# A change to a kernel

A Trainium2 kernel in raw Bass. Each change is traced through the code before it is run; then its result is given, and at the end why.

## The inputs

From the reference program:

~~~python
D_MODEL = 1024
BATCH = 1
SEQ = 512
DEPTH = 2
HEAD_DIM = 64
FOX_HEADS = 8
RET_HEADS = 8
FOX_WIDTH = FOX_HEADS * HEAD_DIM
RET_WIDTH = RET_HEADS * HEAD_DIM
EVEN_MIX_WIDTH = FOX_WIDTH + RET_WIDTH
FOX_Q_BLOCK = 128
RET_CHUNK = 128
EVEN_SIZES = (FOX_WIDTH, FOX_WIDTH, FOX_WIDTH, FOX_HEADS, RET_WIDTH, RET_WIDTH, RET_WIDTH, EVEN_MIX_WIDTH)
EVEN_IN = sum(EVEN_SIZES)
EVEN_SPLITS = tuple(int(v) for v in np.cumsum(EVEN_SIZES)[:-1])
NSA_HEADS = 16
NSA_KV_GROUPS = 4
NSA_HEADS_PER_GROUP = NSA_HEADS // NSA_KV_GROUPS
NSA_WIDTH = NSA_HEADS * HEAD_DIM
NSA_KV_WIDTH = NSA_KV_GROUPS * HEAD_DIM
N_BRANCH = 3
CMP_BLOCK = 32
CMP_STRIDE = 16
CMP_HIDDEN = 256
SLC_BLOCK = 64
SLC_TOPK = 16
WINDOW = 512
NSA_Q_BLOCK = 64
ODD_SIZES = (NSA_WIDTH,) + (NSA_KV_WIDTH,) * 6 + (NSA_HEADS * N_BRANCH, NSA_WIDTH)
ODD_IN = sum(ODD_SIZES)
ODD_SPLITS = tuple(int(v) for v in np.cumsum(ODD_SIZES)[:-1])
RMS_EPS = 1e-6
GN_EPS = 1e-5
NEG = -1e30
FORCE_BONUS = 1e6
def setup_inputs(seed=0):
    out = dict(first_inputs(seed))
    for name, value in second_inputs(seed + 1).items():
        if name != "x":
            out[name + "_2"] = value
    return out
def setup_inputs(seed=0):
    import zlib
    import numpy as np
    out = dict(_drawn_inputs(seed))
    spreads = {}
    factors = {'even_b_f': 3.383,
     'odd_b_gate': 4.829,
     'odd_pe_k': 8.0,
     'odd_pe_v': 2.674,
     'norm_mix_2': 3.634,
     'norm_mem_2': 23.878,
     'norm_ffn_2': 12.174,
     'hg_out_gain_2': 21.301,
     'sa_q_gain_2': 134.562,
     'sa_k_gain_2': 113.313,
     'mem_q_gain_2': 8.0,
     'mem_k_gain_2': 25.074}
    for name, (base, spread) in spreads.items():
        noise = np.random.default_rng([zlib.crc32(name.encode()), seed]).standard_normal(out[name].shape)
        drawn = base * np.exp(spread * noise) if base else spread * noise
        out[name] = __import__('jax').numpy.asarray(drawn.astype(out[name].dtype))
    for name, factor in factors.items():
        out[name] = (out[name] * factor).astype(out[name].dtype)
    return out
~~~

## The kernel

This version passes the check below. Parts that the changes do not touch are left out, as marked.

~~~python
from contextlib import ExitStack
import numpy as np
import concourse.bass as bass
from concourse import mybir
f32 = mybir.dt.float32
f32r = mybir.dt.float32r
bf16 = mybir.dt.bfloat16
u32 = mybir.dt.uint32
ALU = mybir.AluOpType
ACT = mybir.ActivationFunctionType
AX = mybir.AxisListType
P = 128
T = 512
NT = T // P
D = 1024
# ... lines 16 to 22 left out
RMS_EPS = 1e-6
# ... lines 24 to 26 left out
HALVES = [64, 32, 16, 8, 4, 2, 1]
# ... lines 28 to 42 left out
FOX_UNITS, ODD_UNITS, MEM_UNITS, SA_UNITS = 16, 64, 8, 8
SEC_FIRST = FOX_UNITS + ODD_UNITS
# ... lines 45 to 61 left out
def step_width(s):
    return 2 * P if SEC_FIRST <= s < SEC_FIRST + MEM_UNITS else P * step_tile(s) + P
def rows_of(h):
    return slice(HD * h, HD * h + HD)
def program(nc, w, c, out):
    ctx = ExitStack()
    with ctx:
        def sb(on, name, shape, dt=f32):
            return on.enter_context(nc.sbuf_tensor(name, shape, dt))
        made = {}
        def sem(name):
            if name not in made:
                made[name] = ctx.enter_context(nc.semaphore(name))
            return made[name]
        lay_x = ExitStack()
        G_E = sb(lay_x, "hg_decay", [P, 2, 4, T])
        lay_x.close()
        X = sb(ctx, "x_tokens", [P, NT, D])
# ... lines 80 to 109 left out
        SS = sb(ctx, "mean_squares", [P, 64])
        RS = sb(ctx, "rstd", [P, 64])
# ... lines 112 to 114 left out
        PSUM = sb(ctx, "pair_sums", [P, 4, 8])
# ... lines 116 to 124 left out
        H = sb(lay_h, "h_tokens", [P, NT, D])
# ... lines 126 to 204 left out
        G_F = sb(lay_g, "hg_q_f", [P, 8, T])
        G_N = sb(lay_g, "hg_i_g", [P, NT, D])
        G_B = sb(lay_g, "hg_cumsum", [P, 4, T])
# ... lines 208 to 215 left out
        G_S = sb(lay_g, "hg_state", [P, 4, 3, P])
# ... lines 217 to 219 left out
        lay.close()
        lay = ExitStack()
        sb(lay, "ring_first", [P, NT * D])
        ov = ExitStack()
        A_P = sb(ov, "pair_probs", [P, 2, 2, T])
        A_PT = sb(ov, "pair_probs_t", [P, 2, 2, T])
        F_Q = [sb(ov, f"fox_q_{part}", [P, 2, T], f32r) for part in ("high", "low")]
        F_K = [sb(ov, f"fox_k_{part}", [P, 2, T], f32r) for part in ("high", "low")]
        ov.close()
        ovo = ExitStack()
        sb(ovo, "pair_buffers", [P, 8 * T])
# ... lines 231 to 239 stand in the diff
        sb(ovh, "ring_second_stays", [P, 8 * T])
        SCO = sb(ovh, "index_scores", [P, 3, T])
        MX8 = sb(ovh, "max8", [P, 8])
        IWR = sb(ovh, "index_w_rows", [8, T])
        RL = sb(ovh, "index_relu", [P, 2, T])
        ovh.close()
        RD = H[:, 0:2, 0:T], H[:, 2:4, 0:T]
        ffn = ExitStack()
        sb(ffn, "ring_second_still_there", [P, 8 * T])
        FH = sb(ffn, "ffn_high", [P, NF, T], f32r)
        FLO = sb(ffn, "ffn_low", [P, NF, T], f32r)
# ... lines 251 to 253 left out
        PS = ctx.enter_context(nc.psum_tensor("psum", [P, 8, 512], f32))
# ... lines 255 to 280 left out
        def _(sp):
            def chunk(n, parts):
                if n >= R:
                    sp.wait_ge(split_ready, n - R + 1)
                for at, src in parts:
                    sp.dma_start(RAW[:, n % R, :, at:at + src.shape[1]],
# ... lines 287 to 291 left out
            def small(k, mat, a):
                if k:
                    sp.wait_ge(sem("small_done"), k)
                sp.dma_start(SMR[:, :, :], mat[:, a:a + SMALL].rearrange("(k p) n -> p k n", p=P)).then_inc(
# ... lines 296 to 298 left out
            sp.dma_start(ID[:, :], c["identity"]).then_inc(sem("identity"), 16)
            chunk(0, [(0, we[0:256, 0:512])])
            sp.dma_start(X[:, :, 0:512], x[:, :, 0:512]).then_inc(sem("x_loaded0"), 16)
            chunk(1, [(0, we[256:512, 0:512])])
            sp.dma_start(X[:, :, 512:D], x[:, :, 512:D]).then_inc(sem("x_loaded1"), 16)
            for r in range(2, R):
                chunk(r, [(0, we[256 * r:256 * r + 256, 0:512])])
            sp.dma_start(H[:, 0:2, :], w["mem_2"][0].rearrange("(t p) d -> p t d", p=P)).then_inc(sem("mem_loaded"), 16)
# ... lines 307 to 321 left out
            for i, name in enumerate(("odd_wk1", "odd_wv1")):
                load_block(CH[("odd_qa", "odd_qb")[i]], wo, [(0, 512 * i, 512)])
                for r in range(R):
                    n = CH[("cmp_k", "cmp_v")[i]] + r
                    sp.wait_ge(split_ready, n - R + 1)
                    sp.dma_start(RAW[:, n % R, :, :].rearrange("p a (b n) -> p (a b) n", b=2),
# ... lines 328 to 332 left out
            sp.wait_ge(sem("cmp_shifted"), NT)
            for i in range(4):
                for gp in (0, 2) if i % 2 == 0 else (0, 1):
                    q = SNAKE[i % 2][gp][1]
                    if i:
                        before = 3 - [one for _, one in SNAKE[(i - 1) % 2]][::-1].index(q)
                        sp.wait_ge(sem("pair_max"), 2 * (FOX_UNITS + 16 * (i - 1) + 4 * before + 4))
                    sp.dma_start(AB[q][:, :, :], c["alibi_causal"][:, 4 * i + 2 * q:4 * i + 2 * q + 2, :]).then_inc(
                        sem(f"alibi{q}"), 16)
            load_block(CH["odd_out"] + R, w["odd_w_out"][0], [(0, 512, 512)])
            w2 = w["w_in_2"][0]
            small(2, w2, 3328)
            load_block(CH["sa_i"], w2, [(0, 2816, 512)])
            for i in range(2):
                load_block(CH["hg_f"] + R * i, w2, [(0, 512 * i, 512)])
            sp.wait_ge(sem("x_scaled"), 1)
            sp.dma_start(SPILL[:, :, :], X[:, :, :]).then_inc(sem("x_spilled"), 16)
            load_block(CH["sa_n"], w2, [(0, 2048, 512)])
            load_block(CH["sa_n"] + R, w2, [(0, 2560, 256), (256, 3400, 256)])
            for i in range(2):
# ... lines 353 to 359 stand in the diff
                load_block(CH["ffn_in"] + R * i, w["w_ffn_in_2"][0], [(0, 256 * i, 256), (256, FF + 256 * i, 256)])
            for i in range(2):
                for r in range(OUT_CHUNKS):
                    chunk(CH["ffn_out"] + OUT_CHUNKS * i + r,
                          [(0, w["w_ffn_out_2"][0][256 * r:256 * r + 256, 512 * i:512 * i + 512])])
            o = out[0].rearrange("(t p) d -> p t d", p=P)
            sp.wait_ge(bank_free, 4 + OUT["ffn_out"] + 4)
            sp.dma_start(o[:, :, 0:512], X[:, :, 0:512]).then_inc(sem("stored"), 16)
            for t in range(NT):
                sp.wait_ge(bank_free, 4 + OUT["ffn_out"] + 4 + t + 1)
                sp.dma_start(o[:, t, 512:D], X[:, t, 512:D]).then_inc(sem("stored"), 16)
            sp.wait_ge(sem("stored"), 16 * 5)
        @block.gpsimd
        def _(pool):
# ... lines 374 to 395 left out
            def power(dst, src):
                return nc.gpsimd.tensor_tensor(dst, src, HALF[:, 0:src.shape[1]], ALU.pow)
            def rstd(use):
                u, nt = NORMS[use], 2 if use == "mem" else NT
                pool.wait_ge(mean_ready, u + 1)
                power(RN[:, u, 0:nt], RM[:, u, 0:nt]).then_inc(rstd_ready, 1)
# ... lines 402 to 444 left out
            def fox_gate(p):
                cols = slice(P * p, P * p + P)
                pool.wait_ge(sem("pair_done"), p + 1)
                nc.gpsimd.tensor_tensor(H[:, :, cols], H[:, :, cols], E_Z[:, :, cols], ALU.mult).then_inc(
# ... lines 449 to 453 left out
            def gn_rows(t):
                return H[:, t, 512:D].rearrange("p (h d) -> p h d", d=HD), slice(8 * t, 8 * t + 8)
            def gn_center(t):
                rows, stat = gn_rows(t)
                pool.wait_ge(sem("gn_mean"), t + 1)
                nc.gpsimd.tensor_tensor(rows, rows, SS[:, stat].unsqueeze(2).to_broadcast((P, 8, HD)),
                                        ALU.subtract).then_inc(sem("gn_centered"), 1)
            gn_center(0)
            for t in range(NT):
# ... lines 463 to 468 left out
                power(RS[:, stat], SS[:, stat])
                nc.gpsimd.drain()
                nc.gpsimd.tensor_tensor(rows, rows, RS[:, stat].unsqueeze(2).to_broadcast((P, 8, HD)), ALU.mult)
                nc.gpsimd.drain()
                nc.gpsimd.tensor_tensor(H[:, t, 512:D], H[:, t, 512:D], E_Z[:, t, 512:D], ALU.mult).then_inc(
# ... lines 474 to 477 left out
            load(BG[:, :], w["odd_b_gate"][0:1, :].to_broadcast((P, 48)), "odd_tables")
# ... lines 479 to 503 left out
            for p in range(16):
                i, gp = divmod(p, 4)
                tile = 2 * i + SNAKE[i % 2][gp][1]
                cols = H[:, :, P * tile:P * tile + P]
                four = cols.rearrange("p t (h d) -> p h t d", d=HD)
# ... lines 509 to 511 left out
                nc.gpsimd.tensor_tensor(four, four, O_T[:, p % 2], ALU.add).then_inc(sem("head_added"), 1)
                if gp >= 2:
                    nc.gpsimd.drain()
                    nc.gpsimd.tensor_tensor(cols, cols, O_Z[:, :, P * tile:P * tile + P], ALU.mult).then_inc(
# ... lines 516 to 520 left out
            load(FING[:, :], w["final_g"].rearrange("(o d) -> o d", o=1).to_broadcast((P, D)), "final_gain")
# ... lines 522 to 530 left out
            split_ahead("hg_f")
            pool.wait_ge(sem("index_relu"), 24)
            pool.wait_ge(sem("index_added"), 24)
            load(G_R[:, :], c["scan_reset"], "scan_reset")
            nc.gpsimd.memset(G_A[:, :, :, :], 0.0).then_inc(sem("hg_zero"), 1)
            split(CH["sa_n"] + R, 1)
            pool.wait_ge(sem("hg_cumsum"), 1)
            load(G_M[:, :, :], c["tree_masks"], "sec_tables")
            split(CH["sa_n"] + 2 * R, 1)
            split(CH["hg_n"] + R, 1, range(2))
            pool.wait_ge(sem("mean_sa"), 1)
# ... lines 542 to 550 stand in the diff
            for r in range(2):
                pool.wait_ge(high_ready, CH["ffn_out"] + 5 * R + r + 1)
                nc.gpsimd.tensor_tensor(WL[:, r], RAW[:, r], WH[:, r].bitcast(f32),
                                        ALU.subtract).then_inc(split_ready, 1)
        @block.scalar
        def _(act):
            def split(n0, blocks, slots=range(R)):
                def body(i):
                    for r in slots:
                        act.wait_ge(raw_ready[r], 32 * (n0 // R + i + 1))
                        act.wait_ge(chunk_done, n0 + R * i + r + 1)
# ... lines 562 to 572 left out
            def split_around_norm(name, use, gain):
# ... lines 574 to 578 left out
                for t in range(NT):
                    act.wait_ge(bank_free, 4 + OUT[name] + 4 + t + 1)
                    square(use, t, X[:, t, :], E_V[:, t, :])
# ... lines 582 to 586 left out
            def square(use, t, src, dst):
                nc.scalar.activation(dst, src, ACT.Square, accum_out=RM[:, NORMS[use], t:t + 1]).then_inc(
# ... lines 589 to 597 left out
            def pair_exp(s, first, last):
# ... lines 599 to 609 left out
                for h in range(2):
# ... lines 611 to 613 left out
                    nc.scalar.activation(A_P[:, s % 2, h, 0:n], PS[:, 2 * (s % 2) + h, 0:n], ACT.Exp,
                                         bias=PMAX[:, s % 4, h:h + 1],
                                         scale=-1.0 if FOX_UNITS <= s < SEC_FIRST else 1.0,
                                         accum_out=PSUM[:, p % 4, 4 * h + t:4 * h + t + 1]).then_inc(
# ... lines 618 to 636 left out
            def sa_squares(c):
# ... lines 638 to 641 left out
                for n in range(14 * c, 14 * c + 14):
                    src, t, a = heads[n]
                    dummy = G_S[:, n % 14 // 4, n % 4 // 2, HD * (n % 2):HD * (n % 2) + HD]
                    last = nc.scalar.activation(dummy, src[:, t, a:a + HD], ACT.Square,
                                                accum_out=SS[:, n:n + 1])
# ... lines 647 to 669 left out
            for t in range(NT):
                square("even", t, X[:, t, :], E_V[:, t, :])
            split(0, 1, range(3, 4))
            act.wait_ge(sem("mem_loaded"), 16)
            for t in range(2):
                square("mem", t, H[:, t, :], H[:, 2 + t, :])
# ... lines 676 to 680 left out
            nc.scalar.activation(FO[:, :], FO[:, :], ACT.Exp, scale=-1.0)
# ... lines 682 to 692 left out
            for p in range(4):
# ... lines 694 to 696 left out
                nc.scalar.activation(H[:, :, 512 + P * p:512 + P * p + P].rearrange("p t (h d) -> p h t d", d=HD),
                                     PS[:, 6 + p % 2, :].rearrange("p (h t d) -> p h t d", h=2, t=4),
                                     ACT.Copy).then_inc(sem("ret_taken"), 1)
            for s in range(FOX_UNITS + 2):
# ... lines 701 to 704 left out
                if t == 3 and p < NT:
                    act.wait_ge(sem("gn_centered"), p + 1)
                    nc.scalar.activation(E_UT[:, 8 + p, :], H[:, p, 512:D], ACT.Square).then_inc(
# ... lines 708 to 728 left out
            def cmp_exp(t):
                act.wait_ge(sem("cmp_shifted"), t + 1)
                nc.scalar.activation(SC[:, t % 2], SC[:, t % 2], ACT.Exp).then_inc(sem("cmp_exp"), 1)
# ... lines 732 to 759 left out
            for s in range(ODD_UNITS + 2):
                pair_exp(FOX_UNITS + s, FOX_UNITS, SEC_FIRST)
                i, gp, t = s // 16, s // 4 % 4, s % 4
                if t == 3 and i < 3 and gp:
                    for n in ((), (0,), (1,), (2, 3))[gp]:
                        odd_high(i + 1, n, FOX_UNITS + s + 1)
            features("odd_y", None)
            split_around_norm("odd_out", "fin", G_SEC)
            small_split(2)
            split_ahead("sa_i")
            for n in range(2 * R):
                relus(n)
# ... lines 772 to 783 stand in the diff
                    nc.scalar.activation(G_B[:, :, :], G_B[:, :, :], ACT.Exp, scale=-1.0)
                    nc.scalar.drain()
                    nc.scalar.activation(G_B[:, :, :], G_B[:, :, :], ACT.Ln, bias=1.0).then_inc(sem("hg_ln"), 1)
                if n == 2:
                    act.wait_ge(sem("hg_logf"), 1)
                    nc.scalar.activation(G_F[:, 4:8, :], G_F[:, 4:8, :], ACT.Sigmoid, scale=-1.0)
                    nc.scalar.activation(G_F[:, 0:4, :], G_F[:, 0:4, :], ACT.Silu).then_inc(sem("hg_qk"), 1)
                if n >= 4 and n < 7:
# ... lines 792 to 797 stand in the diff
                if n in (0, 1):
                    sa_squares(2 + n)
                if n in (0, 1, 3, 4, 6, 7):
                    hg_exp(3 + (0, 1, 3, 4, 6, 7).index(n))
                if n in (5, 6):
                    for k in range(4 * n - 20, 4 * n - 16):
                        sa_feature(k)
            for i in range(2):
# ... lines 806 to 819 stand in the diff
                def high(r, i=i):
                    act.wait_ge(raw_ready[r], 32 * ((CH["ffn_in"] + R) // R + i + 1))
                    act.wait_ge(chunk_done, CH["ffn_in"] + R + R * i + r + 1)
                    nc.scalar.activation(WH[:, r], RAW[:, r], ACT.Copy).then_inc(high_ready, 1)
                for r in range(R - 1):
                    high(r)
                for j in range(2):
                    act.wait_ge(sem("ffn_gate"), 2 + 2 * i + j + 1)
                    nc.scalar.activation(FT[:, j, :], FT[:, j, :], ACT.Silu).then_inc(sem("ffn_silu"), 1)
                for j in range(2):
                    if j:
# ... lines 831 to 841 left out
        def _(dve):
            v = nc.vector
            dve.sem_inc(bank_free, 4)
            dve.sem_inc(sem("ffn_gate"), 2)
            dve.sem_inc(sem("ffn_up"), 2)
            def mean(use, nt=NT):
                u = NORMS[use]
                dve.wait_ge(squares_ready, SQUARED[use])
                v.tensor_scalar(RM[:, u, 0:nt], RM[:, u, 0:nt], 1.0 / D, RMS_EPS, ALU.mult, ALU.add).then_inc(
# ... lines 851 to 878 left out
            def residual(name, use, gain):
# ... lines 880 to 882 left out
                for i in range(2):
                    for j in range(4):
                        wait_out(dve, name, i, j, j == 3)
                        v.tensor_tensor(X[:, j, 512 * i:512 * i + 512], PS[:, j, :],
                                        X[:, j, 512 * i:512 * i + 512], ALU.add).then_inc(bank_free, 1)
                    if i == 0:
                        features(first, gain, range(4))
                if use == "fin":
                    v.drain()
                    for t in range(NT):
                        v.tensor_tensor(E_Z[:, t, :], X[:, t, :], FING[:, :], ALU.mult).then_inc(
# ... lines 894 to 896 left out
            def pair_step(s0, steps, s, take_pair):
                def maximum(h):
# ... lines 899 to 901 left out
                    if s0 == FOX_UNITS:
                        v.tensor_tensor_reduce(bank, bank, AB[SNAKE[(s - s0) // 16 % 2][s // 4 % 4][1]][:, h, T - n:T],
                                               -1.0, -NEG, ALU.add, ALU.min, PMAX[:, s % 4, h:h + 1]).then_inc(
                                                   sem("pair_max"), 1)
                        return
                    v.tensor_reduce(PMAX[:, s % 4, h:h + 1], bank, AX.X, ALU.max, negate=True).then_inc(
# ... lines 908 to 928 left out
            def per_head(cols):
                return cols.rearrange("p (h t) -> p h t", h=2).unsqueeze(3).to_broadcast((P, 2, 4, HD))
# ... lines 931 to 953 left out
            v.tensor_scalar(FL[:, :], FL[:, :], BF[:, :], None, ALU.add)
# ... lines 955 to 961 left out
            v.tensor_tensor_scan(FC[:, :], FO[:, :], FL[:, :], 0.0, ALU.mult, ALU.add)
# ... lines 963 to 988 left out
            def fox_pair(p, values):
                v.tensor_tensor(H[:, :, P * p:P * p + P].rearrange("p t (h d) -> p h t d", d=HD), values,
                                per_head(RSUM[:, :]), ALU.mult).then_inc(sem("pair_done"), 1)
            dve.wait_ge(sem("ret_taken"), 4)
            for s in range(FOX_UNITS + 4):
                pair_step(0, FOX_UNITS, s, fox_pair)
                t = s // 4
                stat = SS[:, 8 * t:8 * t + 8]
                if t < NT and s % 4 == 0:
                    v.tensor_reduce(stat, H[:, t, 512:D].rearrange("p (h d) -> p h d", d=HD), AX.X, ALU.add)
# ... lines 999 to 1001 left out
                stat = SS[:, 8 * t:8 * t + 8]
                if t >= 0 and s % 4 == 0:
                    dve.wait_ge(sem("gn_squared"), t + 1)
                    v.tensor_reduce(stat, E_UT[:, 8 + t, :].rearrange("p (h d) -> p h d", d=HD), AX.X, ALU.add)
                    v.drain()
                    v.tensor_scalar(stat, stat, 1.0 / HD, GN_EPS, ALU.mult, ALU.add).then_inc(sem("mean_gn"), 1)
# ... lines 1008 to 1015 left out
            def cmp_in(i):
                for ab in range(2):
                    n = P - ab
                    v.tensor_tensor(KIN[ab][:, :].rearrange("p (a c) -> p a c", a=8)[:, :, 0:n],
                                    K2[:, i, :, :].rearrange("p g (c a) -> p a (g c)", a=8)[:, :, ab:P],
                                    PE2[:, i, 8 * ab:8 * ab + 8].unsqueeze(2).to_broadcast((P, 8, n)),
                                    ALU.add).then_inc(sem("cmp_in"), 1)
# ... lines 1023 to 1053 left out
            v.tensor_tensor(GATE[:, :, :], PS[:, 5, 0:4 * 48].rearrange("p (t h) -> p t h", t=4),
                            BG[:, :].unsqueeze(1).to_broadcast((P, NT, 48)), ALU.add).then_inc(sem("gate_sum"), 1)
# ... lines 1056 to 1073 left out
            for step in range(NT + 2):
                t = step
                if t < NT:
# ... lines 1077 to 1079 left out
                    v.tensor_tensor(SC[:, t % 2], PS[:, 4, :].rearrange("p (h c) -> p h c", h=16),
                                    CB[:, t], ALU.add).then_inc(sem("cmp_biased"), 1)
                    v.drain()
                    v.tensor_reduce(CMX[:, t, 0, :], SC[:, t % 2], AX.X, ALU.max)
# ... lines 1084 to 1086 left out
                    v.tensor_tensor(SC[:, t % 2], SC[:, t % 2], CMX[:, t, 0, :].unsqueeze(2).to_broadcast(
                        (P, 16, 32)), ALU.subtract).then_inc(sem("cmp_shifted"), 1)
                t = step - 1
                if 0 <= t < NT:
                    dve.wait_ge(sem("cmp_exp"), t + 1)
                    v.tensor_reduce(CMX[:, t, 1, :], SC[:, t % 2], AX.X, ALU.add)
# ... lines 1093 to 1104 left out
                if t >= 0:
                    dve.wait_ge(sem("cmp_values"), t + 1)
                    for k in range(2):
                        v.tensor_tensor(H[:, t, 512 * k:512 * k + 512].rearrange("p (h d) -> p h d", h=8),
                                        PS[:, 6 + k, :].rearrange("p (h d) -> p h d", h=8),
                                        CMX[:, t, 3, 8 * k:8 * k + 8].unsqueeze(2).to_broadcast((P, 8, HD)),
# ... lines 1111 to 1144 left out
            for t in range(NT):
                last = v.scalar_tensor_tensor(X[:, t, :], X[:, t, :], RN[:, f, t:t + 1], FING[:, :], ALU.mult, ALU.mult)
# ... lines 1147 to 1150 left out
            def top_rounds(t, rounds):
                s = SCO[:, t, 0:P * (t + 2)]
                for k in rounds:
                    if k == 0:
                        v.tensor_tensor(s[:, P * (t + 1):], s[:, P * (t + 1):], MASKF[:, :], ALU.add)
                        v.drain()
                    v.max(MX8[:, :], s)
                    v.drain()
                    v.match_replace(s, MX8[:, :], s, TAKEN)
                    v.drain()
                    if k == 15:
                        v.tensor_scalar(SEL[:, t + 1, 0:P * (t + 2)], s, TAKEN / 2, NEG, ALU.is_gt, ALU.mult).then_inc(
                            sem("selected"), 1)
            def take_hg(i):
                for j in range(4):
                    wait_out(dve, "hg_f", i, j, j == 3)
                    scaled(G_F[:, 4 * i + j, :], PS[:, j, :], "sec").then_inc(bank_free, 1)
            for n in range(24):
# ... lines 1169 to 1174 left out
                else:
                    v.scalar_tensor_tensor(SCO[:, t, 0:k], rl, one, SCO[:, t, 0:k], ALU.mult, ALU.add).then_inc(
                        sem("index_added"), 1)
                v.drain()
                if n >= 8:
                    top_rounds(0, range(n - 8, n - 7))
# ... lines 1181 to 1183 left out
            v.scalar_tensor_tensor(G_B[:, :, :], G_F[:, 4:8, :], -1.0, G_F[:, 4:8, :], ALU.mult,
                                   ALU.max).then_inc(sem("hg_abs"), 1)
            top_rounds(1, range(5))
            dve.wait_ge(sem("hg_ln"), 1)
            v.scalar_tensor_tensor(G_L[:, :, :], G_F[:, 4:8, :], 0.0, G_B[:, :, :], ALU.min, ALU.subtract).then_inc(
# ... lines 1189 to 1191 left out
            for h in range(4):
                last = v.tensor_tensor_scan(G_B[:, h, :], G_R[:, :], G_L[:, h, :], 0.0, ALU.mult, ALU.add)
# ... lines 1194 to 1198 left out
            def differences(l):
                if l >= 2:
                    dve.wait_ge(sem("hg_products"), 4 * (l - 1) + 4)
                if l == NL:
                    b = G_B[:, :, :].rearrange("p h (t s) -> p (h t) s", s=P)
                    v.tensor_tensor(G_E[:, l % 2].rearrange("p h (t s) -> p (h t) s", s=P),
                                    b[:, :, P - 1:P].to_broadcast((P, 16, P)), b, ALU.subtract).then_inc(
                                        sem("hg_diff"), 1)
                    return
                s = HALVES[l]
                n = 4 * T // (2 * s)
                lo, up = halves(G_E[:, l % 2], s)
                blo, bup = halves(G_B[:, :, :], s)
                mid = blo[:, :, s - 1:s].to_broadcast((P, n, s))
                v.tensor_tensor(up, bup, mid, ALU.subtract)
                v.tensor_tensor(lo, mid, blo, ALU.subtract).then_inc(sem("hg_diff"), 1)
# ... lines 1215 to 1222 stand in the diff
                v.tensor_tensor(up, up, halves(G_F[:, 0:4, :], s)[1], ALU.mult)
                v.tensor_tensor(lo, lo, halves(G_F[:, 4:8, :], s)[0], ALU.mult).then_inc(sem("hg_mixed"), 1)
            def products(l):
                def queries(ap):
                    if l == NL:
                        return ap.rearrange("p t (n s) -> p t n s", n=1)
                    return ap.rearrange("p t (n s) -> p t n s", s=2 * HALVES[l])[:, :, :, HALVES[l]:]
                m = (l + 1) % (NL + 1)
                for h in range(4):
                    dve.wait_ge(sem("hg_products"), 4 * m + h + 1)
                    mask = queries(G_M[:, l:l + 1, :])
                    v.copy_predicated(queries(G_A[:, h]), mask.to_broadcast((P, 4, mask.shape[2], mask.shape[3])),
                                      queries(PS[:, 4 + h, :].rearrange("p (t q) -> p t q", t=4))).then_inc(
                                          sem("hg_weighted"), 1)
            NL = len(HALVES)
            dve.wait_ge(sem("x_spilled"), 16)
            differences(0)
            top_rounds(1, range(5, 8))
            dve.wait_ge(sem("hg_zero"), 1)
            dve.wait_ge(sem("sec_tables"), 16)
            dve.wait_ge(sem("hg_qk"), 1)
            differences(1)
            mixed(0)
            products(NL)
            top_rounds(1, range(8, 11))
            for l in range(NL):
                mixed(l + 1)
# ... lines 1250 to 1261 stand in the diff
                        sem("mean_sa"), 1)
                if l == 3:
                    dve.wait_ge(sem("rstd_sa"), 1)
                    for ap, a, t, h in ((S_N[:, :, 0:512], 0, 4, 8), (S_N[:, :, 768:D], 32, 4, 4),
                                        (MEMKV[:, :, 0:256], 48, 2, 4)):
# ... lines 1267 to 1278 stand in the diff
                v.tensor_copy(G_S[:, h, 0, :], PS[:, 4 + h, 0:P])
                for t in range(1, 3):
                    v.drain()
                    last = v.scalar_tensor_tensor(G_S[:, h, t, :], G_S[:, h, t - 1, :], G_X[:, h, t:t + 1],
# ... lines 1283 to 1309 stand in the diff
            with dve.Fori(0, BLOCKS["ffn_in"]) as i:
                v.drain()
                for at, j in enumerate(FFN_ORDER):
                    if at == 3:
                        dve.wait_ge(chunk_done, R + CH["ffn_in"] + R * i + R)
                    else:
                        dve.wait_ge(out_done, ODONE["ffn_in"] + 3 * i + at + 1)
                    if j < 2:
                        scaled(FT[:, j, :], PS[:, j, :], "ffn").then_inc(sem("ffn_gate"), 1)
                    else:
# ... lines 1320 to 1329 left out
            dve.sem_inc(bank_free, 4 * BLOCKS["ffn_in"])
            for i in range(2):
                for j in range(4):
# ... lines 1333 to 1336 left out
                    v.tensor_tensor(X[:, j, 512 * i:512 * i + 512], PS[:, 4 - 4 * i + j, :],
                                    X[:, j, 512 * i:512 * i + 512], ALU.add).then_inc(bank_free, 1)
        @block.tensor
        def _(pe):
            mm = nc.tensor.matmul
            pe.sem_inc(chunk_done, R)
            def keep_clock(bank, rounds):
                pe.wait_ge(sem("zero_ready"), 1)
                with pe.Fori(0, rounds):
                    for _ in range(8):
                        mm(PS[:, bank, :], ZERO[:, 0:P], ZERO[:, :], start=True, stop=True, skip_group_check=True)
# ... lines 1348 to 1354 left out
            def features(use, ks=range(NK), columns=None):
                src = X if use in ("even", "odd", "sec", "ffn") else H
                for k in ks:
# ... lines 1358 to 1365 left out
                    if use == "sec_y":
                        if k < 4:
                            pe.wait_ge(sem("hg_gated"), k + 1)
                        else:
                            pe.wait_ge(sem("pair_done"), SEC_FIRST // 4 + (3, 4, 1, 2)[k - 4])
# ... lines 1371 to 1378 left out
            def spread(use, last):
                pe.wait_ge(rstd_ready, RSTD[last])
                pe.wait_ge(act_low, AT[use] + 6)
                for t in range(NT):
                    last = mm(PS[:, 5, P * t:P * t + P], RN[:, NORMS[use], t:t + 1].to_broadcast((P, P)), ID[:, :],
                              start=True, stop=True, skip_group_check=True)
# ... lines 1385 to 1389 left out
            def three(bank, hi_l, lo_l, hi_r, lo_r, start, stop):
                mm(bank, hi_l, hi_r, start=start, stop=False, skip_group_check=True)
                mm(bank, hi_l, lo_r, start=False, stop=False, skip_group_check=True)
                return mm(bank, lo_l, hi_r, start=False, stop=stop, skip_group_check=True)
            def pair_scores(s, q, k, bias_l=None, bias_r=None):
# ... lines 1395 to 1398 left out
                for m, (a, b) in enumerate(((0, 0), (0, 1), (1, 0))):
                    for h in range(2):
                        one = mm(PS[:, 2 * (s % 2) + h, 0:n], q[a][rows_of(h), P * tile:n], k[b][rows_of(h), 0:n],
                                 start=m == 0, stop=m == 2 and bias_l is None, skip_group_check=True)
# ... lines 1403 to 1406 left out
                for h in range(2):
                    mm(PS[:, 2 * (s % 2) + h, 0:n], bias_l[rows_of(h), :], bias_r[rows_of(h), 0:n],
                       start=False, stop=False, skip_group_check=True)
                for h in range(2):
                    mm(PS[:, 2 * (s % 2) + h, n - P:n], IDB[:, :], CAUSAL[:, :], start=False, stop=True,
                       skip_group_check=True).then_inc(sem("pair_scores"), 1)
# ... lines 1413 to 1421 left out
            def pair_values(k, value):
# ... lines 1423 to 1425 left out
                for h in range(2):
# ... lines 1427 to 1429 left out
                    for t in range(nt):
                        last = mm(PS[:, 6 + p % 2, at:at + HD], A_PT[:, k % 2, h, P * t:P * t + P], value(h, t),
                                  start=t == 0, stop=t == nt - 1, skip_group_check=True)
                last.then_inc(sem("pair_values"), 1)
            def block_products(n0, o0, tokens, use, outs=4, order=(0, 1, 2, 3), free=None, between=None,
                               rows=range(R)):
                for r in range(R):
# ... lines 1437 to 1440 left out
                    for at, j in enumerate(order[:outs]):
# ... lines 1442 to 1448 left out
                        for k in range(2):
                            kt = 2 * rows[r] + k
                            s = slice(P * j, P * j + P)
# ... lines 1452 to 1499 left out
            for s in range(18):
                p, k = divmod(s, 4)
                if s < 16:
# ... lines 1503 to 1506 left out
                    for h in range(2):
                        last = mm(PS[:, 2 * (s % 2) + h, 0:T - P * k], E_UT[rows_of(h), 12 + p, P * k:P * k + P],
                                  E_UT[rows_of(h), 8 + p, P * k:T], start=True, stop=True, skip_group_check=True)
                    last.then_inc(sem("ret_scores"), 1)
                if s >= 2:
# ... lines 1512 to 1515 left out
                    for h in range(2):
                        col = 512 + P * p + HD * h
                        for q in range(k, NT):
                            at = 4 * HD * h + HD * q
                            last = mm(PS[:, 6 + p % 2, at:at + HD], A_P[:, s % 2, h, P * (q - k):P * (q - k) + P],
                                      E_V[:, k, col:col + HD], start=k == 0 and q == 0 and h == 0, stop=k == q,
                                      skip_group_check=True)
# ... lines 1523 to 1549 left out
            def cmp_products(i):
                pe.wait_ge(sem("cmp_low"), i + 1)
                for r in range(R):
                    n = CH[("cmp_k", "cmp_v")[i]] + r
                    pe.wait_ge(split_ready, n + 1)
                    for q in range(4):
                        a, s = 4 * r + q, slice(256 * (q % 2), 256 * (q % 2) + 256)
# ... lines 1557 to 1566 left out
            def cmp_second():
                pe.wait_ge(sem("odd_tables"), 16 * 9)
                pe.wait_ge(sem("cmp_hidden"), 4)
                for h in range(2):
                    mm(PS[:, 6, 0:P], W2D[:, h, :, :].rearrange("p a d -> p (a d)"),
                       CHID[:, 0, h, :, :].rearrange("p g c -> p (g c)"), start=h == 0, stop=h == 1,
                       skip_group_check=True)
                for g in range(4):
                    for h in range(2):
                        last = mm(PS[0:32, 6, P + HD * g:P + HD * g + HD], CHID[:, 1, h, g, :], W2[:, 1, h, :],
                                  start=h == 0, stop=h == 1, skip_group_check=True)
                last.then_inc(sem("cmp_kv"), 1)
            def cmp_scores(t):
# ... lines 1580 to 1582 left out
                for pair in range(8):
                    last = mm(PS[:, 4, 64 * pair:64 * pair + 64], O_Q[:, pair, P * t:P * t + P],
                              KCMP[:, pair // 2, :, :].rearrange("p a c -> p (a c)"), start=True, stop=True,
                              skip_group_check=True)
# ... lines 1587 to 1596 left out
            def cmp_values(t):
# ... lines 1598 to 1600 left out
                for g in range(4):
                    last = mm(PS[:, 6 + g // 2, 256 * (g % 2):256 * (g % 2) + 256], CPT[:, g, :],
                              BDV[:, g, :, :].rearrange("p j d -> p (j d)"), start=True, stop=True,
                              skip_group_check=True)
# ... lines 1605 to 1667 left out
            def index_scores(c):
                for n in range(3 * c, 3 * c + 3):
# ... lines 1670 to 1673 left out
                    mm(PS[:, 4 + n % 4, 0:P * t + P], I_Q[half:half + HD, h // 2, P * t:P * t + P],
# ... lines 1675 to 1679 left out
            NL = len(HALVES)
            def level(l):
                m = (l + 1) % (NL + 1)
                if l < NL:
                    pe.wait_ge(sem("hg_mixed"), l + 1)
                else:
                    pe.wait_ge(sem("hg_qk"), 1)
                for h in range(4):
                    if m:
                        pe.wait_ge(sem("hg_weighted"), 4 * m - 4 + h + 1)
                    if l >= 5 and l < NL:
                        pe.wait_ge(sem("sa_features"), 4 * (l - 5) + h + 1)
                    for t in range(NT):
                        s = slice(P * t, P * t + P)
                        lhs, rhs = (G_E[:, l % 2, h, s],) * 2 if l < NL else (G_F[:, 4 + h, s], G_F[:, h, s])
                        last = mm(PS[:, 4 + h, s], lhs, rhs, start=True, stop=True, skip_group_check=True)
# ... lines 1696 to 1705 left out
            def beside_sa(g, at):
                if (g, at) == (4, 2):
                    level(NL)
# ... lines 1709 to 1732 left out
            for i in range(2):
                block_products(CH["hg_n"] + R * i, OUT["hg_n"] + 4 * i, True, "sec",
                               between=lambda r, at, i=i: beside_hg(R * i + r, at))
            pe.wait_ge(sem("hg_mixed"), NL + 1)
            for h in range(4):
                pe.wait_ge(sem("hg_weighted"), 4 * NL + h + 1)
                for t in range(3):
                    last = nc.tensor.transpose(PS[:, 4 + h, P * t:P * t + P], G_E[:, NL % 2, h, P * t:P * t + P],
                                               ID[:, :])
                last.then_inc(sem("hg_k_turned"), 1)
            pe.wait_ge(bank_free, 4 + OUT["hg_n"] + 4)
# ... lines 1744 to 1763 stand in the diff
                queries, keys = (M_Q[:, b, :], M_K[:, b, :]) if p < 2 else (S_QK[:, b, :], S_QK[:, 2 + b, :])
                pe.wait_ge(sem("pair_probs"), 2 * (s - 1))
                if p >= 2 and q:
                    pe.wait_ge(sem("selected"), q)
                for h in range(2):
                    one = mm(PS[:, 2 * (s % 2) + h, 0:n], queries[rows_of(h), P * q:P * q + P], keys[rows_of(h), 0:n],
                             start=True, stop=p < 2, skip_group_check=True)
                    if p < 2:
                        one.then_inc(sem("pair_scores"), 1)
                if p >= 2:
                    for h in range(2):
                        mm(PS[:, 2 * (s % 2) + h, 0:n], IDB[:, :], SEL[:, q, 0:n], start=False, stop=True,
                           skip_group_check=True).then_inc(sem("pair_scores"), 1)
            def sec_value(k, h, t):
                p = k // 4 - SEC_FIRST // 4
                col = P * (p % 2) + HD * h
                return MEMKV[:, t, 256 + col:256 + col + HD] if p < 2 else S_N[:, t, 512 + col:512 + col + HD]
            wait_group(pe, "hg_n")
            pe.wait_ge(sem("sa_features"), 8)
            for s in range(SEC_FIRST, SEC_FIRST + MEM_UNITS + SA_UNITS + 3):
                if s < SEC_FIRST + MEM_UNITS + SA_UNITS:
# ... lines 1785 to 1795 stand in the diff
            out_and_turn("sec_out", "sec_y", "ffn")
            block_products(CH["ffn_in"], 0, False, "ffn", 4, FFN_ORDER,
                           lambda at: pe.wait_ge(bank_free, 4 + OUT["sec_out"] + 4 + FFN_ORDER[at] + 1),
                           turn_rest("ffn", "sec_out", "ffn"))
            with pe.Fori(1, BLOCKS["ffn_in"]) as i:
                def free(at, i=i):
                    pe.wait_ge(sem("ffn_up" if at % 2 else "ffn_gate"), 2 * i + at // 2 + 1)
                block_products(CH["ffn_in"] + R * i, 0, False, "ffn", 4, FFN_ORDER, free)
            for i in range(2):
                if i:
                    pe.wait_ge(sem("ffn_gate"), 2 + NF)
                    pe.wait_ge(sem("ffn_up"), 2 + NF)
                for r in range(OUT_CHUNKS):
# ... lines 1809 to 1812 left out
                    for t in range(NT):
                        s = slice(P * t, P * t + P)
# ... lines 1815 to 1849 left out
    masks.append(np.eye(P, dtype=bool))
# ... lines 1851 to 1874 left out
~~~

## The check

Each version is built for the chip and then run in the instruction-level simulator with its race detector on. The run must end, and the outputs must be finite and agree with the reference within bounds. A version can fail by a data race, a semaphore race, a deadlock, NaN or inf, wrong values, a read of memory that it has not written, or a refusal by the build. The simulator fills memory that was never written with NaN and refuses most reads of bytes that still belong to an earlier tile.

## Change 1, to the kernel above

~~~diff
--- before.py
+++ after.py
@@ -231,9 +231,7 @@
         O_S = [sb(ovo, f"odd_k_q_{part}", [P, 4, T], f32r) for part in ("high", "low")]
         ovo.close()
         ovg = ExitStack()
-        sb(ovg, "pairs_before_keys", [P, 8 * T])
-        G_KT = sb(ovg, "hg_key_tokens", [P, 4, 3, P])
-        sb(ovg, "max8_there", [P, 8])
+        sb(ovg, "scores_before_weights", [P, 8 * T + 3 * T + 8])
         G_A = sb(ovg, "hg_weights", [P, 4, 4, P])
         ovg.close()
         ovh = ExitStack()
@@ -353,7 +351,7 @@
                 load_block(CH["hg_n"] + R * i, w2, [(0, 1024 + 512 * i, 512)])
             load_block(CH["sec_out"], w["w_out_2"][0], [(0, 0, 512)])
             sp.wait_ge(sem("x_spilled"), 16)
-            sp.wait_ge(sem("hg_out"), 4)
+            sp.wait_ge(sem("hg_kv"), 4)
             sp.dma_start(X[:, :, :], SPILL[:, :, :]).then_inc(sem("x_back"), 16)
             load_block(CH["sec_out"] + R, w["w_out_2"][0], [(0, 512, 512)])
             for i in range(BLOCKS["ffn_in"]):
@@ -542,9 +540,8 @@
             power(RS[:, 0:56], SS[:, 0:56]).then_inc(sem("rstd_sa"), 1)
             split(CH["hg_n"] + R, 1, range(2, R))
             split(CH["hg_n"] + 2 * R, 1)
-            for h in range(4):
-                pool.wait_ge(sem("mean_hgo"), h + 1)
-                power(RS[:, 4 * h:4 * h + 4], SS[:, 4 * h:4 * h + 4]).then_inc(sem("rstd_hgo"), 1)
+            pool.wait_ge(sem("mean_hgo"), 1)
+            power(RS[:, 0:16], SS[:, 0:16]).then_inc(sem("rstd_hgo"), 1)
             split_around_norm("sec_out", "ffn")
             split_ahead("ffn_in")
             split(CH["ffn_out"] + R, 4)
@@ -772,12 +769,9 @@
                 high(CH["hg_f"] // R + 1, n // R, n % R)
             NL = len(HALVES)
             def hg_exp(e):
-                if e <= NL:
-                    act.wait_ge(sem("hg_diff"), e + 1)
-                else:
-                    act.wait_ge(sem("hg_buffer_free"), 1)
-                nc.scalar.activation(G_E[:, e % 2], G_E[:, e % 2] if e <= NL else G_B[:, :, :],
-                                     ACT.Exp).then_inc(sem("hg_exp"), 1)
+                act.wait_ge(sem("hg_diff"), min(e, NL) + 1)
+                buf = G_E[:, e % 2] if e <= NL else G_B[:, :, :]
+                nc.scalar.activation(buf, buf, ACT.Exp).then_inc(sem("hg_exp"), 1)
             def beside_sa(n):
                 if n == 1:
                     act.wait_ge(sem("hg_abs"), 1)
@@ -792,6 +786,7 @@
                     hg_exp(n - 4)
                 if n == 4:
                     nc.scalar.activation(G_X[:, :, :], G_B[:, :, P - 1::P], ACT.Exp).then_inc(sem("hg_lasts"), 1)
+                    nc.scalar.drain()
                 if n in (5, 7):
                     sa_squares((n - 5) // 2)
             def beside_hg(n):
@@ -806,14 +801,12 @@
                 split_and_take("sa_n", i, S_N[:, :, 512 * i:512 * i + 512], beside_sa, ACT.Identity, "sec")
             for i in range(2):
                 split_and_take("hg_n", i, G_N[:, :, 512 * i:512 * i + 512], beside_hg, (ACT.Identity, ACT.Silu)[i], "sec")
-            for h in range(4):
-                act.wait_ge(sem("hg_out"), h + 1)
-                for t in range(NT):
-                    last = nc.scalar.activation(G_F[:, h, P * t:P * t + P], PS[:, 4 + h, P * t:P * t + P],
-                                                ACT.Square, accum_out=SS[:, 4 * h + t:4 * h + t + 1])
-                last.then_inc(sem("hg_squared"), 1)
             for s in range(SEC_FIRST, SEC_FIRST + MEM_UNITS + SA_UNITS + 2):
                 pair_exp(s, SEC_FIRST, SEC_FIRST + MEM_UNITS + SA_UNITS)
+                if s == SEC_FIRST + 1:
+                    for h in range(4):
+                        act.wait_ge(sem("hg_out"), h + 1)
+                        nc.scalar.activation(G_F[:, h, :], PS[:, 4 + h, :], ACT.Square).then_inc(sem("hg_squared"), 1)
             features("sec_y", G_HG)
             split_around_norm("sec_out", "ffn", G_FFN)
             with act.Fori(0, BLOCKS["ffn_in"]) as i:
@@ -1215,8 +1208,8 @@
             def mixed(l):
                 dve.wait_ge(sem("hg_exp"), l + 1)
                 if l >= NL:
-                    side = G_F[:, 4:8, :] if l == NL else G_F[:, 0:4, :]
-                    v.tensor_tensor(G_E[:, l % 2], G_E[:, l % 2], side, ALU.mult).then_inc(sem("hg_mixed"), 1)
+                    buf, side = (G_E[:, l % 2], G_F[:, 4:8, :]) if l == NL else (G_B[:, :, :], G_F[:, 0:4, :])
+                    v.tensor_tensor(buf, buf, side, ALU.mult).then_inc(sem("hg_mixed"), 1)
                     return
                 s = HALVES[l]
                 lo, up = halves(G_E[:, l % 2], s)
@@ -1250,12 +1243,10 @@
                 products(l)
                 if l + 2 <= NL:
                     differences(l + 2)
-                if l == NL - 1:
-                    dve.sem_inc(sem("hg_buffer_free"), 1)
                 if l < 2:
                     top_rounds(1, range(11 + 3 * l, min(14 + 3 * l, 16)))
                 else:
-                    top_rounds(2, range((16 * l - 32) // 5, (16 * l - 16) // 5))
+                    top_rounds(2, range((12 * l - 24) // 5, (12 * l - 12) // 5))
                 if l == 2:
                     dve.wait_ge(sem("sa_squared"), 4)
                     v.tensor_scalar(SS[:, 0:56], SS[:, 0:56], 1.0 / HD, RMS_EPS, ALU.mult, ALU.add).then_inc(
@@ -1267,12 +1258,13 @@
                         four = ap.rearrange("p t (h d) -> p t h d", d=HD)
                         v.tensor_tensor(four, four, RS[:, a:a + t * h].rearrange("p (t h) -> p t h", t=t).unsqueeze(
                             3).to_broadcast((P, t, h, HD)), ALU.mult).then_inc(sem("sa_normed"), 1)
-            mixed(NL + 1)
-            v.drain()
+            def key_tokens(h):
+                return G_E[:, 0, h, 0:3 * P].rearrange("p (t d) -> p t d", t=3)
             for h in range(4):
                 dve.wait_ge(sem("hg_k_turned"), h + 1)
-                v.tensor_copy(G_KT[:, h], PS[:, 4 + h, 0:3 * P].rearrange("p (t d) -> p t d", t=3)).then_inc(
+                v.tensor_copy(key_tokens(h), PS[:, 4 + h, 0:3 * P].rearrange("p (t d) -> p t d", t=3)).then_inc(
                     sem("hg_kt"), 1)
+            mixed(NL + 1)
             dve.wait_ge(sem("hg_lasts"), 1)
             for h in range(4):
                 dve.wait_ge(sem("hg_kv"), h + 1)
@@ -1283,27 +1275,38 @@
                                                   PS[:, 4 + h, P * t:P * t + P], ALU.mult, ALU.add)
                 last.then_inc(sem("hg_state"), 1)
             wait_group(dve, "hg_n")
-            for h in range(5):
+            def hg_take():
+                for h in range(4):
+                    dve.wait_ge(sem("hg_out"), h + 1)
+                    v.tensor_tensor(H[:, :, P * h:P * h + P], PS[:, 4 + h, :].rearrange("p (t d) -> p t d", t=4),
+                                    G_N[:, :, 512 + P * h:512 + P * h + P], ALU.mult).then_inc(sem("hg_taken"), 1)
+            def hg_mean():
+                dve.wait_ge(sem("hg_squared"), 4)
+                v.tensor_reduce(SS[:, 0:16], G_F[:, 0:4, :].rearrange("p h (t d) -> p (h t) d", d=P), AX.X, ALU.add)
+                v.drain()
+                v.tensor_scalar(SS[:, 0:16], SS[:, 0:16], 1.0 / P, RMS_EPS, ALU.mult, ALU.add).then_inc(
+                    sem("mean_hgo"), 1)
+            def hg_gate(h):
+                if h == 0:
+                    dve.wait_ge(sem("rstd_hgo"), 1)
                 s = slice(P * h, P * h + P)
-                if h < 4:
-                    dve.wait_ge(sem("hg_squared"), h + 1)
-                    cols = slice(4 * h, 4 * h + 4)
-                    v.tensor_scalar(SS[:, cols], SS[:, cols], 1.0 / P, RMS_EPS, ALU.mult, ALU.add).then_inc(
-                        sem("mean_hgo"), 1)
-                    v.tensor_tensor(H[:, :, s], PS[:, 4 + h, :].rearrange("p (t d) -> p t d", t=4),
-                                    G_N[:, :, 512 + P * h:512 + P * h + P], ALU.mult)
-                if h:
-                    s = slice(P * h - P, P * h)
-                    dve.wait_ge(sem("rstd_hgo"), h)
-                    v.drain()
-                    v.tensor_tensor(H[:, :, s], H[:, :, s], RS[:, 4 * h - 4:4 * h].unsqueeze(2).to_broadcast(
-                        (P, NT, P)), ALU.mult).then_inc(sem("hg_gated"), 1)
+                v.tensor_tensor(H[:, :, s], H[:, :, s], RS[:, 4 * h:4 * h + 4].unsqueeze(2).to_broadcast(
+                    (P, NT, P)), ALU.mult).then_inc(sem("hg_gated"), 1)
             def sec_pair(p, values):
                 at = 512 + P * ((p - SEC_FIRST // 4 + 2) % 4)
                 v.tensor_tensor(H[:, :, at:at + P].rearrange("p t (h d) -> p h t d", d=HD), values,
                                 per_head(RSUM[:, :]), ALU.mult).then_inc(sem("pair_done"), 1)
             for s in range(SEC_FIRST, SEC_FIRST + MEM_UNITS + SA_UNITS + 4):
                 pair_step(SEC_FIRST, MEM_UNITS + SA_UNITS, s, sec_pair)
+                u = s - SEC_FIRST
+                if u == 1:
+                    hg_take()
+                if 2 <= u < 6:
+                    top_rounds(2, range(10 + u, 11 + u))
+                if u == 6:
+                    hg_mean()
+                if 9 <= u < 13:
+                    hg_gate(u - 9)
             features("sec_y", G_HG)
             residual("sec_out", "ffn", G_FFN)
             spread(4, "ffn")
@@ -1744,20 +1747,22 @@
             for h in range(4):
                 pe.wait_ge(sem("hg_kt"), h + 1)
                 for t in range(3):
-                    last = mm(PS[:, 4 + h, P * t:P * t + P], G_KT[:, h, t, :], G_N[:, t, P * h:P * h + P],
+                    last = mm(PS[:, 4 + h, P * t:P * t + P], G_E[:, 0, h, P * t:P * t + P],
+                              G_N[:, t, P * h:P * h + P],
                               start=True, stop=True, skip_group_check=True)
                 last.then_inc(sem("hg_kv"), 1)
-            pe.wait_ge(sem("hg_mixed"), NL + 2)
-            for h in range(4):
-                pe.wait_ge(sem("hg_state"), h + 1)
-                for t in range(NT):
-                    s = slice(P * t, P * t + P)
-                    last = mm(PS[:, 4 + h, s], G_A[:, h, t, :], G_N[:, t, P * h:P * h + P],
-                              start=True, stop=t == 0, skip_group_check=True)
-                    if t:
-                        last = mm(PS[:, 4 + h, s], G_E[:, (NL + 1) % 2, h, s], G_S[:, h, t - 1, :],
-                                  start=False, stop=True, skip_group_check=True)
-                last.then_inc(sem("hg_out"), 1)
+            def hg_out():
+                pe.wait_ge(sem("hg_mixed"), NL + 2)
+                for h in range(4):
+                    pe.wait_ge(sem("hg_state"), h + 1)
+                    for t in range(NT):
+                        s = slice(P * t, P * t + P)
+                        last = mm(PS[:, 4 + h, s], G_A[:, h, t, :], G_N[:, t, P * h:P * h + P],
+                                  start=True, stop=t == 0, skip_group_check=True)
+                        if t:
+                            last = mm(PS[:, 4 + h, s], G_B[:, h, s], G_S[:, h, t - 1, :],
+                                      start=False, stop=True, skip_group_check=True)
+                    last.then_inc(sem("hg_out"), 1)
             def sec_scores(s):
                 p, q, n = s // 4 - SEC_FIRST // 4, step_tile(s), step_width(s)
                 b = p % 2
@@ -1785,11 +1790,15 @@
                     sec_scores(s)
                 if SEC_FIRST + 2 <= s < SEC_FIRST + MEM_UNITS + SA_UNITS + 2:
                     if s == SEC_FIRST + 2:
-                        pe.wait_ge(sem("hg_gated"), 2)
+                        pe.wait_ge(sem("hg_taken"), 2)
+                        pe.wait_ge(sem("hg_squared"), 2)
                     pair_turn(s - 2)
+                if s == SEC_FIRST + 1:
+                    hg_out()
                 if s >= SEC_FIRST + 3:
                     if s == SEC_FIRST + 3:
-                        pe.wait_ge(sem("hg_gated"), 4)
+                        pe.wait_ge(sem("hg_taken"), 4)
+                        pe.wait_ge(sem("hg_squared"), 4)
                     pair_values(s - 3, lambda h, t, k=s - 3: sec_value(k, h, t))
             keep_clock(0, W_HGO)
             features("sec_y")
~~~

### Trace

**1. Hunks in order.**
- Layout: `G_KT` is dropped. One filler of 8T+3T+8 floats precedes `G_A`.
- sp: `x_back` waits `hg_kv` 4 instead of `hg_out` 4.
- pool: one `mean_hgo` wait and one 16-column `power`.
- act: `hg_exp(8)` works in place on `G_B`, and a drain follows `hg_lasts`. The squares of banks 4..7 move to step SEC_FIRST+1 and write `G_F[:, h, :]` with no accumulator.
- dve: `mixed(NL+1)` works on `G_B`. `hg_buffer_free` is dropped, `top_rounds(2)` is spread out, and key tokens go to `G_E[:, 0]`. New `hg_take`, `hg_mean` and `hg_gate` run inside the pair loop.
- pe: `hg_kv` reads `G_E[:, 0]`, `hg_out` moves to step SEC_FIRST+1 and reads `G_B`. The bank waits become `hg_taken` plus `hg_squared`.

**2. Layout.** The old prefix was 8T + 4·3·128 + 8 = 4096 + 1536 + 8 floats. The new one is 8T+3T+8, the same 5640, so `G_A` keeps its address. `SCO` sits at 8T with length 3T and `MX8` follows it. With `G_KT` gone, no other printed buffer is written over the scores in `SCO` before the late `top_rounds(2)`, so it still finds its scores.

**3. Does `x_back` overwrite a live `G_E`?** `G_E` holds 2·4·512 = 4096 floats at the address of `X`, which is also 4096. Its last users are these:
- the transposes of `G_E[:, NL % 2]` = `G_E[:, 1]`;
- the copies into `key_tokens(h)` in `G_E[:, 0]`;
- the `hg_kv` matmuls.

The matmuls wait `hg_kt`, and the Trainium skill's TensorE page states that matmuls complete in program order. `hg_kv` at 4 therefore covers all three, and the old reader in `hg_out` now uses `G_B`.

**4. Is `G_E[:, 0]` free when key tokens land there?** It last held level 6, read by `level(6)` on PE. DVE waits `hg_k_turned` ≥ h+1, signalled by a later PE instruction, so those reads are finished. ACT's `hg_exp(6)` is earlier still, because `mixed(6)` waited on it.

**5. Is `G_B` safe to overwrite?** For e=8, `min(e, NL) + 1` is 8. `differences(7)` gives the eighth `hg_diff`, and it is DVE's last read of the cumulative sum. The `G_X` activation reads `G_B` at `beside_sa(4)` on ACT, is followed by a drain, and precedes every `beside_hg`. `mixed(8)` waits `hg_exp` ≥ 9 and multiplies by `G_F[:, 0:4, :]`, as before but in another buffer. PE waits `hg_mixed` ≥ 9 before reading `G_B`. The printed pair-loop writers go to `A_P`, `H`, `PMAX` and `SS`; some lines between `G_B` and the ring are left out.

**6. Top rounds.** For l = 2..6, (12l−24)//5 gives starts 0, 2, 4, 7, 9 and ends at 12, so rounds 0..11. Steps u = 2..5 call `range(10 + u, 11 + u)`, which are rounds 12, 13, 14, 15. Each round runs once, and round 15 raises `selected`. The SA steps begin at u = 8, so PE's `selected` wait cannot block DVE before u = 5.

**7. Does the loop deadlock?** PE at SEC_FIRST+1 issues scores, then `hg_out`, which waits `hg_mixed` 9 and `hg_state` 1..4. DVE raises all of these before its pair loop. ACT then squares and DVE takes. PE at SEC_FIRST+2 needs `hg_taken` 2 and `hg_squared` 2, and at SEC_FIRST+3 needs 4 of each. Both engines supply these at step 1, so no cycle appears in the printed lines.

**8. Norm.** `hg_mean` waits `hg_squared` 4 and reduces `G_F` viewed as (h t) by d; strides 512 and 128 merge cleanly into 16 groups. It drains, scales `SS[:, 0:16]` and raises `mean_hgo` to 1. Pool writes `RS[:, 0:16]`. `hg_gate(0)` at u = 9 waits `rstd_hgo` 1, and `RS[:, 4h:4h+4]` is in t order. `hg_gated` reaches 4 at u = 12, as `features("sec_y")` requires. Overwriting `G_F` follows `hg_out`, hence `mixed(8)`'s reads.

**9. Who reads banks 4..7 after `hg_out`, and in what order?** The removed DVE code began with `dve.wait_ge(sem("hg_squared"), h + 1)` and only then multiplied `PS[:, 4 + h, :]`, so ACT had left bank 4+h before DVE entered it. Now ACT runs
`act.wait_ge(sem("hg_out"), h + 1)` then `activation(G_F[:, h, :], PS[:, 4 + h, :], ACT.Square)`,
while DVE runs
`dve.wait_ge(sem("hg_out"), h + 1)` then `tensor_tensor(H[...], PS[:, 4 + h, :]..., ...)`.

At h = 0 both waits are met by the same increment of `hg_out` to 1. Both then read all 512 columns of bank 4 on all 128 partitions. The same happens at h = 1 (bank 5), h = 2 (bank 6) and h = 3 (bank 7).

**10. Is there another edge between the two?** DVE's first `hg_squared` wait is in `hg_mean` at u = 6, long after `hg_take`. ACT has no printed wait on `hg_taken`. The earlier `pair_step`/`pair_exp` handshake at step 1 ends before either bank access. PE's two waits order only its own later writes, so ACT and DVE stay unordered at every h. Can two reads clash? The data bytes do not change. Yet the Trainium skill's PSUM page says any two different engines on one bank and quadrant at once raise `PSUM_COLLISION`, ScalarE read with VectorE read included, and that the readers mostly get wrong data.

**11. Remaining places.** `hg_kv` overwrites the transposes only after `hg_kt`, and `hg_out` overwrites `hg_kv` only after `hg_state`. `hg_gate` follows `hg_take` on DVE with `hg_mean`'s drain between. The new operands are fp32, SBUF or a single PSUM input, legal for their engines.

**12. Weighing.** Buffers, counts and arithmetic close. What remains open is the lost `hg_squared` wait: ACT and DVE are released together onto banks 4..7. The doubt is whether the detector counts two reads as a bank conflict. The forecast is a PSUM bank conflict at `hg_take`, first on bank 4.

Verdict before the run: it fails with a data race (chance of passing: 36 in 100).

### Result

The version failed with a data race.

~~~text
PsumBankConflict: PSUM bank conflict (core 0): Activation READ(psum) and the earlier DVE READ(psum) both use PSUM bank 4, partitions 0-31, and nothing orders them: the earlier instruction is DVE instruction #914 and engine Activation is only synchronized with DVE instructions through #913.
Prior Instruction I-4755 : DVE TensorTensor wait:S[hg_out]>=1 out=[dt.float32@h_tokens_set:[[4096, 128], [1024, 4], [1, 128]]] in=[dt.float32@psum_set+2048:[[4096, 128], [1, 512]], dt.float32@hg_i_g_set+512:[[4096, 128], [1024, 4], [1, 128]]] op=AluOpType.mult  update:S[hg_taken]++1
Current Instruction I-2687 : ACT Activation wait:S[hg_out]>=1 out=[dt.float32@hg_q_f_set:[[4096, 128], [1, 512]]] in=[dt.float32@psum_set+2048:[[4096, 128], [1, 512]], 0, 1, 0] func=ActivationFunctionType.Square  update:S[hg_squared]++1
~~~

## Trying a fix

Steps 9 and 10 found this. DVE #914 is `hg_take` at h = 0, I-2687 the first square; both wait `hg_out` ≥ 1 and read bank 4, and ACT is ordered only through #913. `hg_take` must wait `hg_squared` h+1, for all four banks.

~~~diff
--- before.py
+++ after.py
@@ -1278,5 +1278,5 @@
             def hg_take():
                 for h in range(4):
-                    dve.wait_ge(sem("hg_out"), h + 1)
+                    dve.wait_ge(sem("hg_squared"), h + 1)
                     v.tensor_tensor(H[:, :, P * h:P * h + P], PS[:, 4 + h, :].rearrange("p (t d) -> p t d", t=4),
                                     G_N[:, :, 512 + P * h:512 + P * h + P], ALU.mult).then_inc(sem("hg_taken"), 1)
~~~

Each square raises `hg_squared` by one on completion, so DVE enters bank 4+h only after ACT has left it, and `hg_out` is implied. The squares follow `pair_exp` of step 1, whose maxima DVE issues before `hg_take`; #913 fits that, so no cycle is expected. PE's waits for 2 and 4 stay reachable. The remaining risk is a later fault hidden by this one, in buffers or left-out waits of the pair loop. Chance of passing: 84 in 100.

The patched version passed the check.

The run confirms that the per-head order on banks 4..7 is enough for the check; the patched version was not run on a chip. The patch cures the fault: only the overlap of both readers on one bank goes, and the deferral stays. `hg_taken` now implies `hg_squared` for each head, so PE's two `hg_squared` waits at those steps are redundant, not wrong. The forecast's link from #913 to the maxima of step 1 rests on left-out lines of `pair_exp` and `pair_step`.

## Why change 1 failed

The deciding rule comes from the message and from the Trainium skill's PSUM page: a conflict goes by bank and 32-partition quadrant and includes read against read. Before the change, `dve.wait_ge(sem("hg_squared"), h + 1)` stood in front of DVE's multiply and kept ACT and DVE apart on each bank.

A chip would be harmed if the reads overlap: the PSUM page measured ScalarE read against VectorE read raising `PSUM_COLLISION`, with mostly wrong data read. This kernel on a chip is not run.

The trace in hindsight. Steps 9 and 10 decided it, and they hold. The recount agrees: prefix 5640 both ways, rounds 0..11 plus 12..15, `hg_gated` at 4 by u = 12.

Step 10's remark on the `pair_step`/`pair_exp` handshake rested on left-out lines; the message shows that ACT's order behind DVE stopped just short of `hg_take`. Step 5 also left some lines between `G_B` and the ring open, and the run of the patched version reports nothing there. Its list of printed pair-loop writers was too short: in that loop `top_rounds` also writes `SCO`, `MX8` and `SEL`, the squares write `G_F`, and the exponentials accumulate into `PSUM`. None of these is `G_B`, so the slip did not touch the verdict. Step 12's doubt, whether two reads count as a bank conflict, is settled: they do.

To carry over. When a change moves two engines' reads of a PSUM bank and drops the semaphore that put one reader after the other, check that a wait still orders them. Under the PSUM page's bank and quadrant rule, read against read by ScalarE and VectorE needs that order too.
